# A change to a kernel

A Trainium2 kernel in raw Bass. Each change is traced through the code before it is run; then its result is given, and at the end why.

## The inputs

From the reference program:

~~~python
D_MODEL = 2048
BATCH = 1
SEQ = 256
DEPTH = 2
DEC_BATCH = 8
DEC_SEQ = 1
PAST_LEN = 2048
PAGE_SIZE = 128
N_EVEN = (DEPTH + 1) // 2
N_ODD = DEPTH // 2
N_HEADS = 16
HEAD_DIM = 96
KV_HEADS = 4
HPG = N_HEADS // KV_HEADS
ATT_W = N_HEADS * HEAD_DIM
KVW = 2 * KV_HEADS * HEAD_DIM
CMP_BLOCK = 32
SEL_BLOCK = 64
SEL_RATIO = SEL_BLOCK // CMP_BLOCK
TOP_K = 16
WINDOW = 512
SEL_QBLK = 32
WIN_QBLK = 128
ROPE_THETA = 10000.0
SCALE = HEAD_DIM ** -0.5
FORCE = 1e9
NEG = -1e30
CONV_CH = D_MODEL // 4
CONV_W = 31
POOL_CH = D_MODEL // 4
POOL_WINDOWS = (2, 4, 8, 16)
POOL_GROUPS = len(POOL_WINDOWS)
POOL_GC = POOL_CH // POOL_GROUPS
POOL_STATE = max(POOL_WINDOWS) - 1
SGU_CH = D_MODEL - POOL_CH
SGU_GROUPS = 4
SGU_GC = SGU_CH // SGU_GROUPS
CHUNK = 128
D_FF = 4 * D_MODEL
ALPHA = (2 * DEPTH) ** 0.25
BETA = (8 * DEPTH) ** -0.25
LN_EPS = 1e-5
EVEN_IN = ATT_W + 3 * KVW + 3 * N_HEADS + 2 * CONV_CH
EVEN_CAT = ATT_W + CONV_CH
ODD_IN = POOL_CH + 2 * SGU_CH
~~~

The reference program's inputs, by name, type and shape:

~~~text
x_prompt: float32 [1, 256, 2048]
x_sample: float32 [8, 1, 2048]
cache_cmp_kv: float32 [1, 160, 128, 2, 4, 96]
cache_sel_kv: float32 [1, 160, 128, 2, 4, 96]
cache_win_kv: float32 [1, 8, 512, 2, 4, 96]
state_conv: float32 [1, 8, 30, 512]
state_pool: float32 [1, 8, 15, 512]
page_table: int32 [8, 16]
w_in_even: float32 [1, 2048, 4912]
w_out_even: float32 [1, 2048, 2048]
cmp_pe_k: float32 [1, 32, 96]
cmp_pe_v: float32 [1, 32, 96]
cmp_w_k: float32 [1, 96, 96]
cmp_w_v: float32 [1, 96, 96]
conv_w: float32 [1, 31, 512]
conv_b: float32 [1, 512]
conv_ln_g: float32 [1, 512]
conv_ln_b: float32 [1, 512]
w_in_odd: float32 [1, 2048, 3584]
w_out_odd: float32 [1, 2048, 2048]
pool_w: float32 [1, 4, 128, 128]
pool_scale: float32 [1, 512]
sgu_ln_g: float32 [1, 1536]
sgu_ln_b: float32 [1, 1536]
sgu_w: float32 [1, 4, 128, 128]
sgu_b: float32 [1, 4, 128]
mlp_w1: float32 [2, 2048, 8192]
mlp_w2: float32 [2, 8192, 2048]
ln_mix_g: float32 [2, 2048]
ln_mix_b: float32 [2, 2048]
ln_ffn_g: float32 [2, 2048]
ln_ffn_b: float32 [2, 2048]
~~~

## The kernel

This version passes the check below. Parts that the changes do not touch are left out, as marked.

~~~python
import numpy as np
import concourse.bass as bass
from concourse import mybir
from concourse.alu_op_type import AluOpType as ALU
from contextlib import ExitStack
from collections import namedtuple
from itertools import islice
F32 = mybir.dt.float32
F32R = mybir.dt.float32r
I32 = mybir.dt.int32
ACT = mybir.ActivationFunctionType
AX = mybir.AxisListType
D = 2048
SEQ = 256
NB = 8
NT = SEQ + NB
KT = D // 128
# ... lines 18 to 28 left out
EPS = 1e-5
# ... lines 30 to 32 left out
G_EIN, G_EOUT, G_MLP0, G_OIN, G_OOUT, G_MLP1, G_END = 0, 10, 14, 46, 53, 57, 89
# ... lines 34 to 58 left out
def build(nc, io):
    with ExitStack() as ctx:
        base = nc.sbuf_base + (-nc.sbuf_base) % 32
        room = (nc.sbuf_usable_end - base) // 128 * 128 - 128
        ctx.enter_context(nc.sbuf_tensor("whole_buffer", [128, room // 4], F32))
        class Region:
            def __init__(self, start, end):
                self.next, self.end, self.at = start, end, {}
            def __call__(self, name, shape, dt=F32):
                size = 4
                for n in shape[1:]:
                    size *= n
                self.at[name] = self.next
                self.next += size + (-size) % 32
                assert self.next <= self.end, (name, "over by", self.next - self.end)
                return nc.alloc_sbuf_tensor_at(name, shape, dt, offset=base + self.at[name])
# ... lines 75 to 78 left out
        stage = new("stage", [128, 4, NT])
# ... lines 80 to 97 left out
        a_yacc, a_sq = new.at["yacc"], new.at["sq"]
# ... lines 99 to 153 left out
        c2 = Region(region_c, region_b)
# ... lines 155 to 157 left out
        ktp = c2("ktp", [HD, 2, 2, SEQ])
# ... lines 159 to 165 left out
        def part(i):
            g, kind, sub = i // 6, i // 3 % 2, i % 3
            return g, kind, min(sub, 1), (0, 0, 2)[sub], (4, 2, 2)[sub]
        def k_landed(u):
            return 16 * sum(1 if v < 8 else 2 for v in range(u % 4, u + 1, 4))
        def v_landed(u):
            return 16 * sum(1 if v < 8 else 2 for v in range(u % 5, u + 1, 5))
        o = Region(region_a, a_yacc)
        pext = o("pext", [128, 4, 15 + SEQ])
# ... lines 175 to 190 stand in the diff
        pd = o("pd", [128, 4, NT])
        w1s = o("w1s", [128, SEQ + 15])
        psa = ctx.enter_context(nc.psum_tensor("psa", [128, 4, 512], F32))
        psm = ctx.enter_context(nc.psum_tensor("psm", [128, 4, 512], F32))
        s = Semaphores(*[ctx.enter_context(nc.semaphore(n)) for n in SEMS])
        raw = [s.raw0, s.raw1, s.raw2, s.raw3]
        pg = [s.pg0, s.pg1, s.pg2, s.pg3]
        kin = [s.k0, s.k1, s.k2, s.k3]
# ... lines 199 to 201 left out
        def C(name, lo=0, hi=None, parts=128):
            return const[0:parts, OFF[name] + lo:OFF[name] + (CONST[name] if hi is None else hi)]
        def Pm(name, lo=0, hi=None, parts=128):
            return param[0:parts, POFF[name] + lo:POFF[name] + (PARAM[name] if hi is None else hi)]
        ident = C("ident")
# ... lines 207 to 214 left out
        def _(sp):
            def weights(G, p):
                if not (isinstance(G, int) and G == 0):
                    sp.wait_ge(s.lo_ready, 4 * G + p - 3)
                sp.dma_start(wraw[:, p, :], io.w[bass.ds(G, 1), p].rearrange("a q n -> q (a n)")).then_inc(raw[p], 16)
            def pages(j, r):
                ids = [sp.value_load(ptab[0:1, bass.ds(j * PAGES + 2 * r + q, 1)], min_val=0, max_val=io.cmp.shape[0] - 1)
# ... lines 222 to 244 left out
            for u in range(40):
# ... lines 246 to 253 left out
                for q in range(2):
                    i = page_id(r, 4 * c + q)
                    sp.dma_start(kbuf[:, u % 4, q, :], io.selk[bass.ds(i, 1)].rearrange("a d n -> d (a n)")).then_inc(kin[u % 4], 16)
            for u in range(40):
# ... lines 258 to 265 left out
                for q in range(2):
                    i = page_id(r, 4 * c + q)
                    sp.dma_start(vbuf[:, u % 5, q, :], io.selv[bass.ds(i, 1)].rearrange("a q n -> q (a n)")).then_inc(vin[u % 5], 16)
# ... lines 269 to 282 left out
        def _(pool):
# ... lines 284 to 291 left out
            for n in range(4):
                m = 5 if n < 2 else 4
                pool.dma_start(bass.AP(io.o_kv_s.tensor, 128 * n, [[3 * KVW, NB], [512, m], [1, 128]]),
                               tsam[32 * n + 24:32 * n + 32, 3:3 + m, :]).then_inc(s.stored, 16)
            pool.wait_ge(s.rope_done, 1)
            pool.dma_start(io.o_rot[0], rows[:, 2, :]).then_inc(s.stored, 16)
            pool.dma_start(io.o_rot[1], rows[:, 3, :]).then_inc(s.stored, 16)
            pool.wait_ge(s.bank_done, 4 * G_EOUT)
            pool.dma_start(tri[:].rearrange("p a b -> p (a b)"), io.tri).then_inc(s.tri_in, 16)
            for u in range(8, 40):
                if u == 20:
                    pool.wait_ge(s.glu_done, 8)
                    pool.dma_start(io.o_conv_p, uext[:, :, SEQ:SEQ + CONV_W - 1]).then_inc(s.stored, 16)
                    pool.dma_start(io.o_conv_s, usx[:].rearrange("p c b w -> p (c b w)")).then_inc(s.stored, 16)
                pool.wait_ge(s.k_used, u - 3)
                for q in (2, 3):
                    at = PAGES * (u % 8) + 4 * (u // 8 - 1) + q
                    i = pool.value_load(ptab[0:1, at:at + 1], min_val=0, max_val=io.cmp.shape[0] - 1)
                    pool.dma_start(kbuf[:, u % 4, q, :], io.selk[bass.ds(i, 1)].rearrange("a d n -> d (a n)"))\
                        .then_inc(kin_p[u % 4], 16)
            for u in range(8, 40):
                pool.wait_ge(s.v_used, u - 4)
                for q in (2, 3):
                    at = PAGES * ((u - 8) // 4) + 4 * (u % 4) + q
                    i = pool.value_load(ptab[0:1, at:at + 1], min_val=0, max_val=io.cmp.shape[0] - 1)
                    pool.dma_start(vbuf[:, u % 5, q, :], io.selv[bass.ds(i, 1)].rearrange("a q n -> q (a n)"))\
# ... lines 318 to 321 left out
            for r in range(NB):
                pool.wait_ge(s.bank_done, 4 * (G_MLP0 + 1 + 3 * r))
                pool.dma_start(io.o_win[r], io.win[r, 1:512]).then_inc(s.win_out, 16)
            pool.wait_ge(s.x_ready, 64)
            nc.gpsimd.memset(pext[:, :, 0:15], 0.0).then_inc(s.padded, 1)
            pool.dma_start(psx[:].rearrange("p c b w -> p (c b w)"), io.stpool).then_inc(s.pool_in, 16)
            pool.wait_ge(s.z_tot, 2)
            pool.dma_start(wst[:].rearrange("p g i -> p (g i)"), io.sguw).then_inc(s.odd_in, 16)
# ... lines 330 to 345 stand in the diff
            mm = nc.tensor.matmul
            def group(G, hi, lo, xbase=None, hooks=None, w=NT):
                nt = tiles(G)
                for p in range(4):
                    pe.wait_ge(s.lo_ready, 4 * G + p + 1)
                    if xbase is not None:
                        pe.wait_ge(xbase[0], min(xbase[1] + 4 * (p + 1), xbase[2]) if len(xbase) > 2 else xbase[1] + 4 * (p + 1))
                    for n in range(nt):
                        if p == 0 and not (isinstance(G, int) and G == 0):
                            pe.wait_ge(s.bank_free, 4 * G - 3 + n)
                        for kk in range(4):
# ... lines 357 to 360 left out
                            mm(out, wh, hi[:, k, 0:w], start=(k == 0), stop=False)
                            mm(out, wh, lo[:, k, 0:w], start=False, stop=False)
                            last = mm(out, wl, hi[:, k, 0:w], start=False, stop=(k == KT - 1))
                        if p == 3:
                            last.then_inc(s.bank_done, 1 if n < nt - 1 else 5 - nt)
                        elif n == nt - 1:
# ... lines 367 to 369 left out
            def t_pair(j, half):
                pe.wait_ge(s.bank_free, 4 * j)
                if not (isinstance(j, int) and j == 1 and half == 0):
                    pe.wait_ge(s.tok_copied, 2 * j - 2 + half)
                for n in range(2):
                    for t in range(2):
                        last = nc.tensor.transpose(psm[:, 0, (2 * n + t) * 128:(2 * n + t + 1) * 128],
                                                   stage[:, 2 * half + n, 128 * t:128 * t + 128], ident)
# ... lines 378 to 420 left out
            def gates():
# ... lines 422 to 425 left out
                mm(psm[0:32, 0, 96:144], hg[0:48, 4, NT - 32:NT], ident[0:48, 0:48], start=True, stop=True).then_inc(s.gate_tr, 1)
# ... lines 427 to 454 left out
            def last_hooks(p, n):
# ... lines 456 to 463 left out
                if p == 3 and n == 3:
                    pe.wait_ge(s.rows_copied, 1)
                    nc.tensor.transpose(psm[0:HD, 0, 256:384], rows[:, 0, :], ident).then_inc(s.q_tr, 1)
            group(8, xhi, xlo, None, last_hooks)
            def query_hooks(p, n):
                if n < 2:
                    return
                if p == 0:
# ... lines 472 to 474 left out
                    nc.tensor.transpose(psm[0:HD, 0, 128:256], rows[:, 1, :], ident).then_inc(s.q_tr, 1)
# ... lines 476 to 483 left out
                if p == 3:
                    pe.wait_ge(s.lift_done, 1)
                    pe.wait_ge(s.rows_copied, 1)
                    mm(psm[:, 1, 0:NCB], C("gsum"), plift[:], start=True, stop=True).then_inc(s.cmp_gs, 1)
                    nc.tensor.transpose(psm[:, 2, 0:128], pcx[:], ident).then_inc(s.pc_tr, 1)
# ... lines 489 to 630 left out
            for g in range(KVH):
                for t in range(2):
                    if g or t:
                        pe.wait_ge(s.o_read, 2 * g + t)
                    mm(psm[:, 2, 0:KW], pct[32 * g:32 * g + 32, t, :], cvblk[32 * g:32 * g + 32, :], start=True, stop=True).then_inc(s.pv_mm, 1)
# ... lines 636 to 718 left out
            for k in range(12):
                if k >= 2:
                    pe.wait_ge(s.cat_src, k - 1)
# ... lines 722 to 730 left out
            def shift_hook(L):
                def hook(p, n):
                    if p == 0 and n == 3:
                        pe.wait_ge(s.z_sum, L + 1)
                        mm(psm[:, 0, 0:NT], ones, s1[:], start=True, stop=True).then_inc(s.z_mean, 1)
                return hook
            def total_hook(L):
                def hook(p, n):
                    if p == 1 and n == 1:
                        pe.wait_ge(s.z_part, L + 1)
                        mm(psm[:, 0, 0:NT], ones, s1[:], start=True, stop=True)
                        mm(psm[:, 1, 0:NT], ones, s2[:], start=True, stop=True).then_inc(s.z_tot, 1)
                return hook
            def mean_hook(p, n):
                if p == 0 and n == 3:
                    pe.wait_ge(s.z_sum, 4)
                    mm(psm[:, 0, 0:NT], ones, s1[:], start=True, stop=True).then_inc(s.z_mean, 1)
            def norm():
# ... lines 749 to 754 left out
                mm(psm[:, 1, 0:NT], ones, sq[:, KT - 1, :], start=False, stop=True).then_inc(s.z_tot, 1)
# ... lines 756 to 779 left out
                    norm()
            group(G_EOUT, xhi, xlo, (s.x_ready, 20, 32))
            group(G_EOUT + 1, xhi, xlo)
            group(G_EOUT + 2, xhi, xlo, None, shift_hook(0))
            group(G_EOUT + 3, xhi, xlo)
            mlp(G_MLP0, 1, 32, 1)
            group(G_OIN, xhi, xlo, (s.x_ready, 48), total_hook(1), WX)
            group(G_OIN + 1, xhi, xlo, None, None, WX)
# ... lines 788 to 832 stand in the diff
            group(G_OIN + 6, xhi, xlo, None, mix_hook, WX)
            group(G_OOUT, xhi, xlo, (s.x_ready, 64))
            group(G_OOUT + 1, xhi, xlo)
            group(G_OOUT + 2, xhi, xlo, None, shift_hook(2))
            group(G_OOUT + 3, xhi, xlo)
            mlp(G_MLP1, 3, 80, 65)
        @block.scalar
        def _(act):
            A = nc.scalar.activation
            def split(G, p):
                act.wait_ge(raw[p], 16 * (G + 1))
                if not (isinstance(G, int) and G == 0 and p < 2):
                    if p == 0:
                        act.wait_ge(s.piece_done, 3 * G)
                    elif p == 1:
                        act.wait_ge(s.bank_done, 4 * G)
                    else:
                        act.wait_ge(s.piece_done, 3 * G + p - 1)
                A(whi[:, p % 2, :], wraw[:, p, :], ACT.Copy).then_inc(s.hi_ready, 1)
            def root(n, v):
                act.wait_ge(s.std_in, n)
                A(v, v, ACT.Sqrt).then_inc(s.std_out, 1)
# ... lines 855 to 860 left out
            for q in range(4):
                act.wait_ge(s.x_in, 16)
                A(xhi[:, 4 * q:4 * q + 4, 0:NT], x[:, 4 * q:4 * q + 4, :], ACT.Copy).then_inc(s.x_hi, 1)
            split(0, 0)
            def page_out(j):
# ... lines 866 to 868 left out
                A(psumv[:, bass.ds(j, 1), :], psm[:, 2, 0:KW].rearrange("p (a n) -> p a n", a=1), ACT.Copy).then_inc(s.act_step, 1)
                A(psums[:], psm[:, 2, 0:KW], ACT.Copy).then_inc(s.pg_evac, 1)
            def stage_group(G, nt=4):
                for n in range(nt):
# ... lines 873 to 876 left out
                    A(stage[:, n, :], psa[:, n, 0:NT], ACT.Copy).then_inc(s.bank_free, 1)
# ... lines 878 to 883 left out
            def ts_copy(j):
                act.wait_ge(s.ts_ready, j)
                A(tsam[:, bass.ds(j - 1, 1), :], psm[:, 1, 0:128].rearrange("p (a n) -> p a n", a=1), ACT.Copy).then_inc(s.ts_copied, 1)
# ... lines 887 to 906 left out
            def glu_a(n, bank, G):
                act.wait_ge(s.bank_done, 4 * G + bank + 1)
                A(uext[:, n, CONV_W - 1:], psa[:, bank, 0:SEQ], ACT.Copy).then_inc(s.act_step, 1)
# ... lines 910 to 918 left out
            A(tg[:], psm[0:32, 0, 96:144], ACT.Copy).then_inc(s.gate_copied, 1)
            A(gt[:].rearrange("p t n -> p (t n)"), psm[:, 0, 0:96], ACT.Copy).then_inc(s.gate_copied, 1)
# ... lines 921 to 923 left out
            A(rows[:, 0, :], psm[:, 2, 0:HD], ACT.Copy).then_inc(s.act_step, 1)
            A(sg[:, 0:3], psm[:, 0, 144:147], ACT.Copy).then_inc(s.act_step, 1)
            A(rows[:, 1:6, :].rearrange("p a d -> p (a d)"), psm[:, 2, 0:480], ACT.Copy).then_inc(s.rows_copied, 1)
# ... lines 927 to 931 left out
            A(qtr[:], psm[0:HD, 0, 256:384], ACT.Copy).then_inc(s.qt_copied, 1)
# ... lines 933 to 940 left out
            A(bass.AP(pflat.tensor, pflat.offset, [list(pflat.ap[0]), [32, KVH], [132, NB], [1, 4]]),
              psm[:, 2, 0:128].rearrange("p (g a b) -> p g a b", g=KVH, b=4), ACT.Copy).then_inc(s.pc_copied, 1)
            act.wait_ge(s.pk_mm, 1)
            A(sump[:], psm[0:HD, 3, 0:32], ACT.Copy).then_inc(s.act_step, 1)
# ... lines 945 to 949 left out
            def flip_copy(dst, parts=128, cols=512):
                n = flips["n"]
                act.wait_ge(s.t_mm, n + 1)
                A(dst, psm[0:parts, n % 2, 0:cols], ACT.Copy).then_inc(s.t_cp, 1)
# ... lines 954 to 963 left out
            A(ckp[:], psm[0:HD, 2, 0:32], ACT.Copy).then_inc(s.pk_copied2, 1)
# ... lines 965 to 968 left out
            for r in range(NB):
                if r == 0:
                    act.wait_ge(s.ov_mm, 1)
                    A(ovr[:], psm[:, 3, 0:HD], ACT.Copy).then_inc(s.ov_copied, 1)
                if r == 1:
                    act.wait_ge(s.ov_tr, 1)
                    A(ocs, psm[0:HD, 3, 128:256], ACT.Copy).then_inc(s.ov_turned, 1)
                if r == 2:
                    act.wait_ge(s.ocmp_mm, 1)
                    A(ocf[:], psm[:, 3, 256:256 + HD], ACT.Copy).then_inc(s.ocmp_copied, 1)
# ... lines 979 to 989 left out
            for i in range(25):
# ... lines 991 to 1029 left out
                if i == 14:
                    for n in range(4):
                        act.wait_ge(s.conv_y, n + 1)
                        A(hg[:, n, :], stage[:, n, :], ACT.Square).then_inc(s.conv_sq, 1)
                if i == 16:
                    root(1, rstd[:])
                if i == 17:
                    for n in range(4):
                        act.wait_ge(s.conv_y, 4 + n + 1)
                        A(hg[:, n, :], stage[:, n, :], ACT.Sigmoid).then_inc(s.conv_sig, 1)
            def cat_high(i, k):
                act.wait_ge(s.cat_src, i + 1)
                A(xhi[:, k, 0:NT], stage[:, i % 4, :], ACT.Copy).then_inc(s.cat_hi, 1)
            act.wait_ge(s.o_row, 1)
            act.wait_ge(s.conv_z, 1)
            for i in range(4):
                A(xhi[:, 12 + i, 0:NT], stage[:, i, :], ACT.Copy).then_inc(s.cat_hi, 1)
# ... lines 1047 to 1052 left out
            def residual(i, src, scale):
                act.wait_ge(s.x_in, 32)
                A(yacc[:, 4 * i:4 * i + 4, :], src[:, 4 * i:4 * i + 4, :], ACT.Copy, scale=scale).then_inc(s.y_init, 1)
            def first_groups(G0, n, scale):
                later(G0)
                act.wait_ge(s.stored, 16 * n)
                for i in range(4):
                    residual(i, x, scale)
                split(G0 + 1, 0)
                split(G0 + 1, 1)
                later(G0 + 1)
                split(G0 + 2, 0)
                split(G0 + 2, 1)
# ... lines 1066 to 1068 left out
            def fold(L):
                G2 = (G_MLP0, G_OIN, G_MLP1)[L] - 2
                G3, Gn = G2 + 1, G2 + 2
                def high(k0):
                    act.wait_ge(s.z_cent, 4 * L + 4)
                    for k in range(k0, k0 + 4):
                        A(xhi[:, k, 0:NT], yacc[:, k, :], ACT.Identity, scale=gain(L, k)).then_inc(s.z_hi, 1)
                later(G2)
                A(xhi[:, :, NT:NT + 2], Pm("ln", 32 * L, 32 * L + 32).rearrange("p (a k) -> p k a", a=2), ACT.Copy).then_inc(s.z_edge, 1)
# ... lines 1078 to 1111 left out
            def norm(G):
# ... lines 1113 to 1120 left out
                for k0, m in CHUNKS:
                    for k in range(k0, k0 + m):
                        act.wait_ge(s.ln_norm, k0 + m)
                        A(x[:, k, :], yacc[:, k, :], ACT.Identity, scale=gain(3, k),
                          bias=Pm("ln", 96 + 16 + k, 96 + 17 + k)).then_inc(s.ln_x, 1)
# ... lines 1126 to 1133 left out
            def hidden(G, g, m, hb, first=None):
                later_with(G, first)
                split(G + 1, 0)
                for n in range(4):
# ... lines 1138 to 1140 left out
                    A(stage[:, n, :], stage[:, n, :], ACT.Relu, bias=gb[:, n, 1:2]).then_inc(s.relu_done, 1)
                    act.wait_ge(s.relu_done, hb + 4 * m + n)
                    A(stage[:, n, :], stage[:, n, :], ACT.Square).then_inc(s.sq_done, 1)
                    act.wait_ge(s.sq_done, hb + 4 * m + n)
                    A(hhi[:, bass.ds(4 * g + n, 1), :], stage[:, n:n + 1, :], ACT.Copy).then_inc(s.hh_done, 1)
# ... lines 1146 to 1172 left out
            spread_root(1, G_OIN)
            split(G_OIN + 1, 0)
            act.wait_ge(s.pool_in, 16)
            act.wait_ge(s.padded, 2)
            for n in range(4):
                if n == 1:
                    split(G_OIN + 1, 1)
                act.wait_ge(s.ev_done, 64 + n + 1)
                A(pext[:, n, 15:], stage[:, n, 0:SEQ], ACT.Identity, bias=gb[:, n, 1:2]).then_inc(s.act_step, 1)
# ... lines 1182 to 1193 stand in the diff
                    act.wait_ge(s.piece_done, 3 * (G_OIN + 6) + p + 1)
                else:
                    act.wait_ge(s.bank_done, 4 * G_OOUT)
# ... lines 1197 to 1226 stand in the diff
        def _(dve):
            V = nc.vector
            steps = {"n": 0, "roots": 0}
            def inverse_root(ins, v):
                steps["roots"] += 1
                ins.then_inc(s.std_in, 1)
                dve.wait_ge(s.std_out, steps["roots"])
                step(V.reciprocal(v, v))
            def step(ins):
                steps["n"] += 1
                ins.then_inc(s.dve_step, 1)
                dve.wait_ge(s.dve_step, steps["n"])
            def split(G, p):
                dve.wait_ge(s.hi_ready, 4 * G + p + 1)
                V.tensor_tensor(wlo[:, p % 2, :], wraw[:, p, :], whi[:, p % 2, :].bitcast(F32), ALU.subtract).then_inc(s.lo_ready, 1)
# ... lines 1242 to 1253 left out
            def tok_copy(j, half):
                dve.wait_ge(s.tok_pair, 2 * j - 1 + half)
                dst = tok[:, :, bass.ds((j - 1) * 512 + 256 * half, 256)].rearrange("p t (n c) -> p n t c", n=2)
                V.tensor_copy(dst, psm[:, 0, :].rearrange("p (n t c) -> p n t c", n=2, t=2)).then_inc(s.tok_copied, 1)
            V.memset(st[:], 0.0).then_inc(s.hid_ready, 1)
            for q in range(4):
                dve.wait_ge(s.x_hi, q + 1)
                V.tensor_tensor(xlo[:, 4 * q:4 * q + 4, 0:NT], x[:, 4 * q:4 * q + 4, :], xhi[:, 4 * q:4 * q + 4, 0:NT].bitcast(F32),
                                ALU.subtract).then_inc(s.x_ready, 4)
# ... lines 1263 to 1324 left out
            turn = [bc(C(n).rearrange("p (a d) -> p a d", a=1), 128, 3, 48) for n in ("coss", "sins")]
# ... lines 1326 to 1341 left out
            V.tensor_scalar(pcmp[:], pcmp[:], st[:, 0:1], None, ALU.subtract).then_inc(s.cmp_p, 1)
# ... lines 1343 to 1353 left out
            for t in range(2):
                ins = V.tensor_tensor(cprod[:, t, :].rearrange("p (a g d) -> p a g d", a=2, g=KVH),
# ... lines 1356 to 1394 left out
            for n in range(4):
                V.tensor_tensor(uext[:, n, CONV_W - 1:], uext[:, n, CONV_W - 1:], hg[:, n, 0:SEQ], ALU.mult).then_inc(s.glu_done, 1)
                V.tensor_tensor(usx[:, n, :, CONV_W - 1], unew[:, n, :], hg[:, n, SEQ:NT], ALU.mult).then_inc(s.glu_done, 1)
# ... lines 1398 to 1405 left out
            def taps(m):
                for w, n in islice(tap_order, m):
# ... lines 1408 to 1410 left out
                    else:
                        ins = V.scalar_tensor_tensor(stage[:, n, 0:SEQ], uext[:, n, w:w + SEQ], tap, stage[:, n, 0:SEQ],
# ... lines 1413 to 1417 left out
            def bank_out(c):
                dve.wait_ge(s.k_used, 8 * c + 8)
                if c == 0:
# ... lines 1421 to 1425 left out
                    V.tensor_scalar(st[:, 3:4], st[:, 2:3], st[:, 9:10], None, ALU.subtract).then_inc(s.win_ready, 1)
# ... lines 1427 to 1445 left out
            for t in range(2):
                ins = V.scalar_tensor_tensor(pc[:, t], psa[:, 3, 128 * t:128 * t + 128].rearrange("p (m n) -> p m n", n=8), SCALE,
# ... lines 1448 to 1459 left out
            for t in range(2):
                ins = V.tensor_tensor(pc[:, t], pc[:, t],
# ... lines 1462 to 1502 left out
            def collect(i):
# ... lines 1504 to 1516 left out
                ins = V.tensor_tensor(dst, dst, otmp[:, 0:w], ALU.add)
# ... lines 1518 to 1539 left out
            for i in range(26):
# ... lines 1541 to 1574 left out
                if i == 18:
                    for n in range(4):
                        dve.wait_ge(s.conv_sig, n + 1)
                        ins = V.tensor_tensor(stage[:, n, :], stage[:, n, :], hg[:, n, :], ALU.mult)
# ... lines 1579 to 1607 left out
            def group_sum(i, first, done):
                pair = sq[:, 14:16, :]
                step(V.tensor_tensor(pair, yacc[:, 4 * i:4 * i + 2, :], yacc[:, 4 * i + 2:4 * i + 4, :], ALU.add))
                if first:
                    ins = V.tensor_tensor(s1[:], sq[:, 14, :], sq[:, 15, :], ALU.add)
                else:
                    step(V.tensor_tensor(sq[:, 14, :], sq[:, 14, :], sq[:, 15, :], ALU.add))
                    ins = V.tensor_tensor(s1[:], s1[:], sq[:, 14, :], ALU.add)
# ... lines 1616 to 1619 left out
            def fold(G0, L, y):
# ... lines 1621 to 1633 left out
                for i in range(4):
                    v = yacc[:, 4 * i:4 * i + 4, :]
                    V.tensor_tensor(v, v, along(mean, 4), ALU.subtract).then_inc(s.z_cent, 1)
# ... lines 1637 to 1649 left out
                def low(k0):
                    for k in range(k0, k0 + 4):
                        dve.wait_ge(s.z_hi, KT * L + k + 1)
                        V.scalar_tensor_tensor(xlo[:, k, 0:NT], yacc[:, k, :], Pm("ln", 32 * L + k, 32 * L + k + 1),
                                               xhi[:, k, 0:NT].bitcast(F32), ALU.mult, ALU.subtract).then_inc(s.x_ready, 1)
# ... lines 1655 to 1686 left out
            def evict(G, n, count):
# ... lines 1688 to 1690 left out
                V.scalar_tensor_tensor(stage[:, n, :], mean[:], gb[:, n, 0:1], psa[:, n, 0:NT], ALU.mult, ALU.add).then_inc(s.bank_free, 1)
                dve.wait_ge(s.bank_free, 4 * G + n + 1)
                V.tensor_tensor(stage[:, n, :], stage[:, n, :], rstd[:], ALU.mult).then_inc(s.ev_done, 1)
# ... lines 1694 to 1697 left out
            def final_groups(G0, y):
# ... lines 1699 to 1710 left out
                def center(i):
                    v = yacc[:, 4 * i:4 * i + 4, :]
                    V.tensor_tensor(v, v, along(mean, 4), ALU.subtract).then_inc(s.z_cent, 1)
# ... lines 1714 to 1763 left out
            def hidden(G, g, m, hb, first=None):
# ... lines 1765 to 1771 left out
                for n in range(4):
                    dve.wait_ge(s.hh_done, hb + 4 * m + n)
                    V.tensor_tensor(hlo[:, bass.ds(4 * g + n, 1), :], stage[:, n:n + 1, :],
                                    hhi[:, bass.ds(4 * g + n, 1), :].bitcast(F32), ALU.subtract).then_inc(s.hid_ready, 1)
# ... lines 1776 to 1802 left out
            def odd_evict(g):
                for n in range(4):
                    if g >= 1:
                        dve.wait_ge(s.od_done, 4 * (g - 1) + n + 1)
                    evict(G_OIN + g, n, 64 + 4 * g + n + 1)
            W = SEQ + 15
            def pool_sums(g):
                w = 2 << g
                src, n = pext[:, g, :], 1
                for lev in range(g + 1):
                    dst = (w1s, w2s)[lev % 2]
                    lo = 2 * n - 1
                    step(V.tensor_tensor(dst[:, lo:W], src[:, lo:W], src[:, lo - n:W - n], ALU.add))
                    src, n = dst, 2 * n
                step(V.tensor_tensor(pd[:, g, 0:16], src[:, 15:31], C("poolr", 16 * g, 16 * g + 16), ALU.mult))
                V.tensor_tensor(pd[:, g, 0:16], pd[:, g, 0:16], pext[:, g, 15:31], ALU.subtract)
                V.scalar_tensor_tensor(pd[:, g, 16:SEQ], src[:, 31:W], 1.0 / w, pext[:, g, 31:W], ALU.mult, ALU.subtract)
# ... lines 1820 to 1857 stand in the diff
                                ALU.subtract).then_inc(s.x_ready, 4)
            def odd_evict(g, n):
# ... lines 1860 to 1875 stand in the diff
                .then_inc(s.wst_done, 1)
            pool_sums(0)
            for g in range(1, 5):
                G = G_OIN + g
                split(G, 2)
                whole(1, g - 1)
# ... lines 1882 to 1934 stand in the diff
_KV = 3 * KVW
def host_constants():
    c = np.zeros((128, NCONST), np.float32)
    def put(name, a):
        c[:, OFF[name]:OFF[name] + CONST[name]] = np.asarray(a, np.float32).reshape(-1, CONST[name])
    i = np.arange(128)
    put("ident", np.eye(128))
# ... lines 1942 to 1946 left out
    half = HD // 2
    inv = np.power(np.float32(10000.0), -np.arange(half, dtype=np.float32) / np.float32(half)).astype(np.float32)
# ... lines 1949 to 1953 left out
    put("coss", np.broadcast_to(np.cos(angs), (128, half)))
    put("sins", np.broadcast_to(np.sin(angs), (128, half)))
# ... lines 1956 to 2014 left out
    ins = dict(
        w=np.concatenate(groups, 0),
        x=tokens.T.reshape(KT, 128, NT).transpose(1, 0, 2).reshape(128, KT * NT),
        const=const, tri=tri, param=par,
        pe=np.tile(np.concatenate([v["cmp_pe_k"][0], v["cmp_pe_v"][0]], 1), (4, 1)),
        ptab=v["page_table"].reshape(1, NB * PAGES),
# ... lines 2021 to 2033 left out
    ins = {k: np.ascontiguousarray(a) for k, a in ins.items()}
# ... lines 2035 to 2041 left out
    io = namedtuple("Arrays", list(dram))(**dram)
# ... lines 2043 to 2059 left out
~~~

## The check

Each version is built for the chip and then run in the instruction-level simulator with its race detector on. The run must end, and the outputs must be finite and agree with the reference within bounds. A version can fail by a data race, a semaphore race, a deadlock, NaN or inf, wrong values, a read of memory that it has not written, or a refusal by the build. The simulator fills memory that was never written with NaN and refuses most reads of bytes that still belong to an earlier tile. The race detector takes semaphore waits and drains, with what follows from them, as order. Queue order serves between TensorE's matmuls and transposes, except in the row-tile case below; on another engine it does not order a compute instruction's write after an earlier compute instruction's read, whatever the distance. It also counts as data races, when nothing orders them, two engines on one PSUM bank and 32-partition quadrant, reads included; two matmuls from different row tiles of one tiling mode into one bank and quadrant; and two Pool instructions in which different Q7 cores both read or both write the same 16 partitions, the cores being counted from each operand's start partition. A wait on an engine's compute instruction covers its earlier compute instructions. Most reads of SBUF or PSUM bytes last written under another tensor's name are refused, padding included.

## Change 1, to the kernel above

~~~diff
--- before.py
+++ after.py
@@ -175,16 +175,18 @@
         psx = o("psx", [128, 4, NB, 16])
         ub = o("ub", [128, 12, NT])
         vtok = o("vtok", [128, 2, 1536])
-        bst = o("bst", [128, 12, 8])
+        bst = o("bst", [128, 9, 8])
         ws0 = o("ws0", [128, 4])
         w3s = o("w3s", [128, NB])
         w2s = o("w2s", [128, SEQ + 15])
         o = Region(a_yacc, a_sq)
+        mixb = o("mixb", [128, 12, NT])
+        o = Region(a_sq, room)
         lng = o("lng", [128, 1536])
         lnb = o("lnb", [128, 1536])
-        o = Region(a_sq, room)
-        mixb = o("mixb", [128, 12, NT])
-        vsam = o("vsam", [NB, 1536])
+        lngs = o("lngs", [128, 384])
+        lnbs = o("lnbs", [128, 384])
+        vsam = o("vsam", [128, 384])
         wst = o("wst", [128, 4, 128])
         sgub = o("sgub", [128, 4, 128])
         pw = o("pw", [128, 4, 128])
@@ -330,16 +332,19 @@
             pool.dma_start(sgub[:].rearrange("p g i -> p (g i)"), bass.AP(io.sgub.tensor, 0, [[0, 128], [1, 512]])).then_inc(s.odd_in, 16)
             pool.dma_start(pw[:].rearrange("p g i -> p (g i)"), io.poolw).then_inc(s.odd_in, 16)
             pool.dma_start(ws0[:], io.sguw0).then_inc(s.odd_in, 16)
-            pool.wait_ge(s.x_fin, KT)
             pool.dma_start(lng[:], bass.AP(io.sgulg.tensor, 0, [[0, 128], [1, 1536]])).then_inc(s.pool_in, 16)
             pool.dma_start(lnb[:], bass.AP(io.sgulb.tensor, 0, [[0, 128], [1, 1536]])).then_inc(s.pool_in, 16)
+            for j in range(4):
+                pool.dma_start(lngs[32 * j:32 * j + 32, :], bass.AP(io.sgulg.tensor, 384 * j, [[0, 32], [1, 384]])).then_inc(s.pool_in, 16)
+                pool.dma_start(lnbs[32 * j:32 * j + 32, :], bass.AP(io.sgulb.tensor, 384 * j, [[0, 32], [1, 384]])).then_inc(s.pool_in, 16)
             pool.wait_ge(s.od_done, 4)
             pool.dma_start(io.o_pool_p, pext[:, :, SEQ:SEQ + 15]).then_inc(s.stored, 16)
             pool.dma_start(io.o_pool_s, psx[:].rearrange("p c b w -> p (c b w)")).then_inc(s.stored, 16)
             pool.wait_ge(s.vn_done, 1)
             pool.dma_start(io.o_vn_p, vtok[:, 1, :]).then_inc(s.stored, 16)
-            pool.dma_start(io.o_vn_s, vsam[:]).then_inc(s.stored, 16)
-            pool.wait_ge(s.stored, 16 * 12)
+            for j in range(4):
+                pool.dma_start(io.o_vn_s[:, 384 * j:384 * j + 384], vsam[32 * j + 24:32 * j + 32, :]).then_inc(s.stored, 16)
+            pool.wait_ge(s.stored, 16 * 15)
             pool.wait_ge(s.win_out, 16 * NB)
         @block.tensor
         def _(pe):
@@ -788,45 +793,47 @@
             def v_rows(n, half):
                 pe.wait_ge(s.od_done, 4 * (2 + n))
                 if n and not half:
-                    pe.wait_ge(s.vcopied, 3 * n)
+                    pe.wait_ge(s.vcopied, 2 * n)
                 for i in range(2):
                     for t in range(2):
                         last = nc.tensor.transpose(psm[:, half, (2 * i + t) * 128:(2 * i + t + 1) * 128],
                                                    stage[:, 2 * half + i, 128 * t:128 * t + 128], ident)
-                last.then_inc(s.vtr, 1)
                 if half:
                     for i in range(4):
-                        last = nc.tensor.transpose(psm[0:NB, 2, 128 * i:128 * i + 128], stage[:, i, SEQ:NT], ident)
-                    last.then_inc(s.vtr, 1)
+                        j, c = (4 * n + i) // 3, 128 * ((4 * n + i) % 3)
+                        last = mm(psm[32 * j:32 * j + 32, 2, c:c + 128], stage[:, i, NT - 32:NT], ident, start=True, stop=True)
+                last.then_inc(s.vtr, 1)
             def v_hook(n):
                 return lambda p, c: v_rows(n, p) if c == 3 and p < 2 else None
             def pool_hook(p, c):
                 if p == 0 and c == 3:
                     pe.wait_ge(s.pool_d, 4)
-                    pe.wait_ge(s.vcopied, 9)
+                    pe.wait_ge(s.vcopied, 7)
                     for g in range(4):
                         last = mm(psm[:, g, 0:NT], pw[:, g, :], pd[:, g, :], start=True, stop=True)
                     last.then_inc(s.pool_mm, 1)
-            def mixing(n):
-                if n >= 2:
-                    pe.wait_ge(s.mix_ev, n - 1)
-                for t in range(2):
-                    last = mm(psm[:, n % 2, 128 * t:128 * t + 128], vtok[:, t, 128 * n:128 * n + 128], wst[:, n // 3, :],
-                              start=True, stop=True)
+            def mixing(i):
+                if i >= 3:
+                    pe.wait_ge(s.mix_ev, 2 * i - 4)
+                for n in (2 * i, 2 * i + 1):
+                    for t in range(2):
+                        c = 256 * (n % 2) + 128 * t
+                        last = mm(psm[:, (0, 1, 3)[i % 3], c:c + 128], vtok[:, t, 128 * n:128 * n + 128], wst[:, n // 3, :],
+                                  start=True, stop=True)
                 last.then_inc(s.mix_mm, 1)
             def mix_hook(p, c):
-                i = 4 * (p - 2) + c
-                if not 0 <= i < 6:
-                    return
-                if i == 0:
+                if (p, c) == (0, 1):
                     pe.wait_ge(s.wst_done, 1)
                     pe.wait_ge(s.vn_done, 1)
                     pe.wait_ge(s.cat_src, 16)
                     for n in range(12):
-                        last = nc.tensor.transpose(psm[:, 2, 8 * n:8 * n + 8], vsam[:, 128 * n:128 * n + 128], ident[0:NB, 0:NB])
+                        r = 32 * (n // 3) + 24
+                        last = mm(psm[:, 2, 8 * n:8 * n + 8], vsam[:, 128 * (n % 3):128 * (n % 3) + 128], ident[:, r:r + 8],
+                                  start=True, stop=True)
                     last.then_inc(s.sgs_tr, 1)
-                mixing(2 * i)
-                mixing(2 * i + 1)
+                if (p, c) in MIX_AT:
+                    mixing(MIX_AT.index((p, c)))
+            MIX_AT = ((0, 1), (0, 2), (0, 3), (1, 2), (1, 3), (2, 2))
             for n in range(3):
                 group(G_OIN + 2 + n, xhi, xlo, None, v_hook(n), WX)
             group(G_OIN + 5, xhi, xlo, None, pool_hook, WX)
@@ -1182,12 +1189,9 @@
                 A(psx[:, n, :, 15:16], stage[:, n, SEQ:NT].rearrange("p (b a) -> p b a", a=1), ACT.Identity, bias=gb[:, n, 1:2])\
                     .then_inc(s.od_done, 1)
             def v_copy(n, half):
-                act.wait_ge(s.vtr, 3 * n + half + 1)
+                act.wait_ge(s.vtr, 2 * n + half + 1)
                 A(vtok[:, :, 512 * n + 256 * half:512 * n + 256 * half + 256].rearrange("p t (n c) -> p n t c", n=2),
                   psm[:, half, :].rearrange("p (n t c) -> p n t c", n=2, t=2), ACT.Copy).then_inc(s.vcopied, 1)
-                if half:
-                    act.wait_ge(s.vtr, 3 * n + 3)
-                    A(vsam[:, 512 * n:512 * n + 512], psm[0:NB, 2, :], ACT.Copy).then_inc(s.vcopied, 1)
             def cat_high(p, src, k0):
                 act.wait_ge(s.cat_src, 12 + 4 * p + 4)
                 if p < 3:
@@ -1197,30 +1201,40 @@
                 A(xhi[:, 4 * p:4 * p + 4, 0:NT], src[:, k0:k0 + 4, :], ACT.Copy).then_inc(s.cat_hi, 4)
             for g in range(1, 7):
                 G = G_OIN + g
+                if g == 4:
+                    root(4, bst[:, 0:4, 7])
+                if g == 5:
+                    root(5, bst[:, 4:9, 7])
                 split(G, 2)
                 if 2 <= g < 5:
                     v_copy(g - 2, 0)
                 if g == 5:
-                    root(4, bst[:, 0:8, 7])
-                    root(5, bst[0:NB, 8:12, 7])
+                    act.wait_ge(s.pool_mm, 1)
+                    for i in range(4):
+                        A(pd[:, i, :], psm[:, i, 0:NT], ACT.Identity, scale=Pm("psc", i, i + 1)).then_inc(s.cat_src, 1)
                 if g == 6:
                     cat_high(0, pd, 0)
                 split(G, 3)
                 if 2 <= g < 5:
                     v_copy(g - 2, 1)
+                if g == 4:
+                    A(vsam[:], psm[:, 2, 0:384], ACT.Copy).then_inc(s.vcopied, 1)
                 if g < 5:
                     whole(1, g - 1, x, s.x_fin)
+                if g == 6:
+                    cat_high(1, mixb, 0)
                 split(G + 1, 0)
+                if g == 6:
+                    cat_high(2, mixb, 4)
                 for n in range(4):
                     if n == 1:
                         split(G + 1, 1)
                     act.wait_ge(s.ev_done, 64 + 4 * g + n + 1)
                     dst = ub[:, 4 * (g - 4) + n, :] if g >= 4 else stage[:, n, :]
                     A(dst, stage[:, n, :], ACT.Gelu_apprx_tanh, bias=gb[:, n, 1:2]).then_inc(s.od_done, 1)
-            for p in range(1, 4):
-                cat_high(p, mixb, 4 * p - 4)
+            cat_high(3, mixb, 8)
             act.wait_ge(s.x_ready, 80)
-            first_groups(G_OOUT, 12, 1.0)
+            first_groups(G_OOUT, 15, 1.0)
             fold(2)
             mlp(G_MLP1, 3, 65)
         @block.vector
@@ -1820,38 +1834,40 @@
                 step(V.reduce_sum(w3s[:], psx[:, g, :, 16 - w:16], AX.X))
                 V.scalar_tensor_tensor(pd[:, g, SEQ:NT], w3s[:], 1.0 / w, psx[:, g, :, 15], ALU.mult, ALU.subtract)\
                     .then_inc(s.pool_d, 1)
-            def v_part(i):
-                n = 128 if i < 8 else NB
-                v = vtok[:, i // 4, 384 * (i % 4):384 * (i % 4) + 384] if i < 8 else vsam[:, 384 * (i - 8):384 * (i - 8) + 384]
-                return n, v
-            def v_stats(part):
-                for i in (part, 4 + part, 8 + part):
-                    n, v = v_part(i)
-                    ins = V.bn_stats(bst[0:n, i, 0:6], v)
+            def v_part(part, t):
+                return vtok[:, t, 384 * part:384 * part + 384] if part < 4 else vsam[:]
+            def v_stats(*parts):
+                blocks = [(part, t) for part in parts for t in range(2 if part < 4 else 1)]
+                for part, t in blocks:
+                    ins = V.bn_stats(bst[:, 2 * part + t, 0:6], v_part(part, t))
                 step(ins)
-                for i in (part, 4 + part, 8 + part):
-                    n, v = v_part(i)
-                    ins = V.bn_aggr(bst[0:n, i, 6:8], bst[0:n, i, 0:6])
+                for part, t in blocks:
+                    ins = V.bn_aggr(bst[:, 2 * part + t, 6:8], bst[:, 2 * part + t, 0:6])
                 step(ins)
-            def v_norm(i):
-                n, v = v_part(i)
-                c = 384 * (i % 4)
-                step(V.scalar_tensor_tensor(v, v, bst[0:n, i, 6:7], lng[0:n, c:c + 384], ALU.subtract, ALU.mult))
-                return V.scalar_tensor_tensor(v, v, bst[0:n, i, 7:8], lnb[0:n, c:c + 384], ALU.mult, ALU.add)
+            def v_roots(lo, hi):
+                steps["roots"] += 1
+                V.tensor_scalar(bst[:, lo:hi, 7], bst[:, lo:hi, 7], EPS, None, ALU.add).then_inc(s.std_in, 1)
+            def v_inverse(lo, hi):
+                dve.wait_ge(s.std_out, steps["roots"])
+                step(V.reciprocal(bst[:, lo:hi, 7], bst[:, lo:hi, 7]))
+            def v_norm(part, t):
+                v, i, c = v_part(part, t), 2 * part + t, 384 * part
+                g, b = (lng[:, c:c + 384], lnb[:, c:c + 384]) if part < 4 else (lngs[:], lnbs[:])
+                step(V.scalar_tensor_tensor(v, v, bst[:, i, 6:7], g, ALU.subtract, ALU.mult))
+                return V.scalar_tensor_tensor(v, v, bst[:, i, 7:8], b, ALU.mult, ALU.add)
             def mix_out(n):
-                if n == 0:
-                    dve.wait_ge(s.sgs_tr, 1)
-                dve.wait_ge(s.mix_mm, n + 1)
+                dve.wait_ge(s.mix_mm, n // 2 + 1)
                 g = n // 3
                 V.tensor_scalar(mixb[:, n, SEQ:NT], psm[:, 2, 8 * n:8 * n + 8], ws0[:, g:g + 1], sgub[:, g, 0:1], ALU.mult, ALU.add)
+                c = 256 * (n % 2)
                 V.tensor_tensor(mixb[:, n, 0:SEQ].rearrange("p (t c) -> p t c", t=2),
-                                psm[:, n % 2, 0:SEQ].rearrange("p (t c) -> p t c", t=2),
+                                psm[:, (0, 1, 3)[n // 2 % 3], c:c + SEQ].rearrange("p (t c) -> p t c", t=2),
                                 bc(sgub[:, g:g + 1, :], 128, 2, 128), ALU.add).then_inc(s.mix_ev, 1)
             def gate(p):
-                for n in range(4 * p - 4, 4 * p):
-                    dve.wait_ge(s.mix_ev, n + 1)
-                    dve.wait_ge(s.od_done, 16 + n + 1)
-                    V.tensor_tensor(mixb[:, n, :], mixb[:, n, :], ub[:, n, :], ALU.mult).then_inc(s.cat_src, 1)
+                dve.wait_ge(s.mix_ev, 4 * p)
+                dve.wait_ge(s.od_done, 16 + 4 * p)
+                n = 4 * p - 4
+                V.tensor_tensor(mixb[:, n:n + 4, :], mixb[:, n:n + 4, :], ub[:, n:n + 4, :], ALU.mult).then_inc(s.cat_src, 4)
             def cat_lows(p, src, k0):
                 dve.wait_ge(s.cat_hi, 16 + 4 * p + 4)
                 V.tensor_tensor(xlo[:, 4 * p:4 * p + 4, 0:NT], src[:, k0:k0 + 4, :], xhi[:, 4 * p:4 * p + 4, 0:NT].bitcast(F32),
@@ -1860,16 +1876,16 @@
                 if g >= 1:
                     dve.wait_ge(s.od_done, 4 * (g - 1) + n + 1)
                 if 2 <= g < 5:
-                    dve.wait_ge(s.vtr, 3 * (g - 1))
+                    dve.wait_ge(s.vtr, 2 * (g - 1))
                 evict(G_OIN + g, n, 64 + 4 * g + n + 1)
             def turn(g):
                 for n in range(4):
                     if n == 1:
                         split(G_OIN + g + 1, 0)
                     odd_evict(g, n)
-                split(G_OIN + g + 1, 1)
             spread_root(1, G_OIN)
             turn(0)
+            split(G_OIN + 1, 1)
             dve.wait_ge(s.od_done, 4)
             dve.wait_ge(s.odd_in, 64)
             V.tensor_tensor(wst[:], wst[:], bc(C("tril").rearrange("p (a n) -> p a n", a=1), 128, 4, 128), ALU.mult)\
@@ -1882,53 +1898,56 @@
                 split(G, 3)
                 if g == 1:
                     pool_sums(1)
-                elif g >= 3:
-                    dve.wait_ge(s.vcopied, 3 * (g - 2))
-                    v_stats(g - 3)
+                elif g < 4:
+                    dve.wait_ge(s.vcopied, 2 * (g - 1))
+                    v_stats(g - 2)
+                    if g == 3:
+                        v_roots(0, 4)
+                else:
+                    dve.wait_ge(s.vcopied, 7)
+                    v_stats(2, 3, 4)
+                    v_roots(4, 9)
                 turn(g)
+                split(G + 1, 1)
                 if g < 3:
                     pool_sums(g + 1)
-            dve.wait_ge(s.vcopied, 9)
-            v_stats(2)
-            v_stats(3)
+                elif g == 3:
+                    v_inverse(0, 4)
+                    dve.wait_ge(s.pool_in, 176)
+                    v_norm(0, 0)
+                    v_norm(0, 1)
+            v_inverse(4, 9)
+            v_norm(1, 0)
+            v_norm(1, 1)
             split(G_OIN + 5, 2)
-            for n, lo, hi in ((128, 0, 8), (NB, 8, 12)):
-                inverse_root(V.tensor_scalar(bst[0:n, lo:hi, 7], bst[0:n, lo:hi, 7], EPS, None, ALU.add), bst[0:n, lo:hi, 7])
-            dve.wait_ge(s.pool_in, 48)
-            for i in range(4):
-                v_norm(i)
+            v_norm(2, 0)
+            v_norm(2, 1)
+            v_norm(3, 0)
             split(G_OIN + 5, 3)
-            dve.wait_ge(s.pool_mm, 1)
-            for g in range(4):
-                V.tensor_scalar(pd[:, g, :], psm[:, g, 0:NT], Pm("psc", g, g + 1), None, ALU.mult).then_inc(s.cat_src, 1)
-            for i in range(4, 6):
-                v_norm(i)
+            v_norm(3, 1)
+            v_norm(4, 0).then_inc(s.vn_done, 1)
             turn(5)
-            for i in range(6, 12):
-                ins = v_norm(i)
-            ins.then_inc(s.vn_done, 1)
+            split(G_OIN + 6, 1)
+            dve.wait_ge(s.x_fin, KT)
+            dve.wait_ge(s.sgs_tr, 1)
+            for n in range(6):
+                mix_out(n)
             split(G_OIN + 6, 2)
             cat_lows(0, pd, 0)
-            mix_out(0)
-            mix_out(1)
+            gate(1)
+            mix_out(6)
+            mix_out(7)
             split(G_OIN + 6, 3)
-            for n in range(2, 8):
-                mix_out(n)
-            split(G_OOUT, 0)
-            odd_evict(6, 0)
+            gate(2)
             mix_out(8)
             mix_out(9)
-            odd_evict(6, 1)
+            turn(6)
+            cat_lows(1, mixb, 0)
+            split(G_OOUT, 1)
             mix_out(10)
             mix_out(11)
-            odd_evict(6, 2)
-            odd_evict(6, 3)
-            split(G_OOUT, 1)
-            gate(1)
-            cat_lows(1, mixb, 0)
-            gate(2)
+            gate(3)
             cat_lows(2, mixb, 4)
-            gate(3)
             cat_lows(3, mixb, 8)
             fold(G_OOUT, 2, 3)
             mlp(G_MLP1, 3, 65, 4)
~~~

### Trace

1. The diff in order.
 - Memory: `bst` shrinks to [128, 9, 8]. `mixb` moves onto yacc. `lng`, `lnb`, new `lngs`, `lnbs` and a narrower `vsam` go onto sq.
 - Pool: `wait_ge(s.x_fin, KT)` is removed, eight small `pool_in` loads are added, and the `vsam` store is split in four.
 - PE: the sample transposes become column-tiled matmuls, `vtr` counts 2 per n, and mixing uses banks 0, 1, 3.
 - ACT: copies, roots, pd scaling and `cat_high` move.
 - DVE: stats, roots, norms, `mix_out` and gates are reordered, and `x_fin` is now awaited here.

2. Space. `mixb` takes 12·264·4 = 12672 bytes. yacc holds 16 rows of 1056, which is 16896, so it fits. From a_sq, `lng` and `lnb` take 12288, `lngs` and `lnbs` 3072 and `vsam` 1536, for 16896. `wst` starts there. The old layout put `wst` at 12672 + 6144 = 18816, so the total falls.

3. Are the yacc bytes free when `mixb` is first written? The DVE now has `dve.wait_ge(s.x_fin, KT)` before `mix_out(0)`, and ACT makes x through `whole(1, g - 1, x, s.x_fin)`. At the far end the residual writes of yacc follow `act.wait_ge(s.x_ready, 80)`, which the last `cat_lows` completes. This is ordered.

4. Are the sq bytes free for the early `lng` load? The Pool has passed `pool.wait_ge(s.z_tot, 2)`, signalled by the total matmul after `z_part`. By then the partial sums are in `s1` and `s2`. The body of `whole` is left out, so its possible use of sq cannot be checked. The printed lines show no conflict.

5. The `pool_in` counts. psx gives 16, lng 32, lnb 48, and the eight small loads bring it to 176. `dve.wait_ge(s.pool_in, 176)` is the full total, so no subset of the increments can meet it.

6. `pool_in` has another waiter: ACT runs `act.wait_ge(s.pool_in, 16)` before the g = 0 activations. That wait means "psx landed". Can anything but psx supply those 16? The Pool issues the psx DMA, waits `z_tot` 2, issues four `odd_in` loads, and then goes straight to lng and lnb on `pool_in`. It never waits for `pool_in` itself. The Trainium skill's DMA page says that a completion is up to 16 separate +1 increments from engines that finish independently, and that two DMAs in flight on one semaphore can satisfy a wait before the first has landed. So 12 increments from psx and 4 from lng reach 16.

7. Does another edge order ACT's wait before lng is issued? In the old code it was `pool.wait_ge(s.x_fin, KT)`. `x_fin` comes from ACT's `whole` calls at g = 1..4, after the wait of 16 in ACT's stream. That line is removed. The remaining `z_tot` 2 does not help: ACT reaches the wait after `spread_root(1, G_OIN)`, on the statistics behind that same `z_tot`, so the wait stands beside or after the lng issue. The later `od_done` 4 wait comes after all ten new-position loads. Nothing printed closes this. After such an early pass, ACT writes `psx[:, n, :, 15:16]` while psx may still be loading, which would also be a data race.

8. Sample matmuls: for n = 0, i = 0..3 give j = 0,0,0,1 and c = 0,128,256,0. For n = 2, i = 3 gives block 11, so j = 3, c = 256. All four quadrants and 384 columns of bank 2 are filled before ACT copies `psm[:, 2, 0:384]`. The last 8 of `NT - 32:NT` are the samples, in rows 32j + 24 to 32j + 31, which the store and `ident[:, r:r + 8]` both use. Output starts of 0, 32, 64 and 96 are legal column tiles.

9. `vtr`: 2, 4, 6. `turn(2)` waits 2 before overwriting stage, `turn(4)` waits 6. `vcopied` is 6 half copies plus the vsam copy, which is 7, as `pool_hook` and the g = 4 stats wait.

10. Roots: `v_roots(0, 4)` runs before `turn(3)`, and ACT's `root(4, ...)` starts g = 4, after the g = 3 activations. `v_inverse(0, 4)` comes after `turn(3)`, so there is no cycle. The second pair, 5, has the same form around `turn(4)` and g = 5.

11. Mixing: i = 3 returns to bank 0 and waits `mix_ev` 2, i = 4 waits 4 for bank 1, and i = 5 waits 6 for bank 3. `mix_out(0..5)` needs `mix_mm` 3, raised at hook (0, 3), whose weights were split in `turn(5)`. `mix_out(6)` needs hook (1, 2), also behind a finished split. `mix_out(10)` needs (2, 2), after `split(G_OIN + 6, 2)`. No deadlock shows.

12. `cat_src`: four ACT increments reach 16, then each gate adds 4. Gate 1 follows `sgs_tr`, which follows PE's wait for 16, so those waits have one meaning. pd is overwritten by ACT only after `pool_mm` 1. `stored` rises from 12 to 15 transfers with three more stores, and both waits follow.

13. Weighing: the only open item is the `pool_in` wait of 16 against the lng and later increments. It follows from missing order rather than from chance timing, so a detector of semaphore order should report it on any schedule. The forecast is a semaphore race on `pool_in`.

Verdict before the run: it fails with a semaphore race (chance of passing: 7 in 100).

### Result

The version failed with a semaphore race.

~~~text
SemaphoreRace: Activation (I-16709) waits for semaphore $232 pool_in >= 16, which can be met by Pool (I-4621) (incremented it to 16) and also by Pool (I-4636) (incremented it to 176): on hardware the wait may pass after either.
~~~

## Trying a fix

Steps 6 and 7 found this fault: Activation's wait for `pool_in` >= 16 is meant for psx, I-4621, while the ten loads up to I-4636, at 176, share the count and lost their order when `pool.wait_ge(s.x_fin, KT)` went. A Pool wait for 16 before `lng` orders them after psx and keeps the loads early.

~~~diff
--- before.py
+++ after.py
@@ -333,4 +333,5 @@
             pool.dma_start(pw[:].rearrange("p g i -> p (g i)"), io.poolw).then_inc(s.odd_in, 16)
             pool.dma_start(ws0[:], io.sguw0).then_inc(s.odd_in, 16)
+            pool.wait_ge(s.pool_in, 16)
             pool.dma_start(lng[:], bass.AP(io.sgulg.tensor, 0, [[0, 128], [1, 1536]])).then_inc(s.pool_in, 16)
             pool.dma_start(lnb[:], bass.AP(io.sgulb.tensor, 0, [[0, 128], [1, 1536]])).then_inc(s.pool_in, 16)
~~~

Only psx can meet the new wait, since every other printed `pool_in` load is issued behind it. The later increments then follow the one that Activation counts, and 176 stays a full total. The wait depends on no engine but the DMA, so it adds no deadlock. The risk is a hidden fault: the loads into sq and the moved `wst` rest on `z_tot` 2 alone, and left-out lines may still use those bytes. Chance of passing: 80 in 100.

The patched version passed the check.

The run confirms that holding the ten loads behind psx removes the race on `pool_in`. It also shows none of the hidden faults that the forecast feared. It does not show that each moved region is safe under every timing, and the patched version was not run on a chip. The patch cures the fault and gives up the overlap of psx with these ten loads, while the four `odd_in` loads may still overlap it. Another cure would be a separate semaphore for the ten loads, with the DVE's wait moved to it. Two statements of the try need correcting. Only `lng` and `lnb` had an order to lose, since the eight small loads are new. The loads into sq also stand behind the Pool's earlier `pool.wait_ge(s.x_ready, 64)`, so they do not rest on `z_tot` 2 alone.

## Why change 1 failed

The rule is about order: an increment that a wait does not count is safe when it is ordered after the wait, or after the increments that the wait counted. Before the change lng and lnb had the first kind of order, through `x_fin`, likely raised inside `whole`. The patch gives all ten loads the second kind. By the Trainium skill's DMA page, a chip could have let ACT write psx before it had landed.

The trace in hindsight. Steps 6, 7 and 13 decided it, and they hold.

The second fault named in step 7, ACT's write of `psx[:, n, :, 15:16]` against its load, follows from the same wait. In the patched version psx has landed before any other `pool_in` load is issued, so the wait for 16 means psx again.

Step 4 rested on the left-out body of `whole`. The patched version loads `lng` into the same bytes, later only by the landing of psx, and passed. In the simulator that doubt is settled for this version, as are the mixing, root and space checks of steps 2 and 8 to 12.

To carry over. When a wait is removed or DMAs are issued earlier, list every waiter on the semaphore they raise. A wait below the full total needs an order that keeps later transfers from being issued until it has passed, or until the transfers that it counts have landed.
